# A change to a kernel

A Trainium2 kernel in raw Bass. Each change is traced through the code before it is run; then its result is given, and at the end why.

## The inputs

From the reference program:

~~~python
D_MODEL = 1024
BATCH = 1
SEQ = 512
DEPTH = 2
GRID_W = 64
CTX_LEN = 256
EPS = 1e-6
F_GROUPS = 4
F_GROUP_DIM = D_MODEL // 16
F_WIDTH = F_GROUPS * F_GROUP_DIM
M_HEADS = 4
M_HEAD_DIM = 3 * D_MODEL // 32
M_WIDTH = M_HEADS * M_HEAD_DIM
M_CHUNK = 64
K_CONV = 5
A_HEADS = 4
A_NOPE = 64
A_ROPE = 32
A_V = 3 * D_MODEL // 32
A_WIDTH = A_HEADS * A_V
Q_LORA = D_MODEL // 4
KV_LORA = D_MODEL // 8
Q_BLOCK = 128
ROPE_THETA = 10000.0
MLP_HIDDEN = 4 * D_MODEL
IN_WIDTHS = (F_WIDTH, M_WIDTH, M_WIDTH, M_WIDTH, M_WIDTH, 4 * M_HEADS, Q_LORA, KV_LORA, A_ROPE)
IN_WIDTH = F_WIDTH + 4 * M_WIDTH + 4 * M_HEADS + Q_LORA + KV_LORA + A_ROPE
MIX_WIDTH = F_WIDTH + M_WIDTH + A_WIDTH
N_META = 16
MIX_WIDTH_2 = D_MODEL
FOX_WIDTH = MIX_WIDTH_2 // 2
RET_WIDTH = MIX_WIDTH_2 - FOX_WIDTH
FOX_HEAD_DIM = 64
FOX_HEADS = FOX_WIDTH // FOX_HEAD_DIM
RET_HEADS = 4
RET_HEAD_DIM = RET_WIDTH // RET_HEADS
D_FF = -(-8 * D_MODEL // (3 * 256)) * 256
BLOCK_Q = 128
RET_CHUNK = 128
def setup_inputs(seed=0):
    out = dict(first_inputs(seed))
    for name, value in second_inputs(seed + 1).items():
        if name != "x":
            out[name + "_2"] = value
    return out
def setup_inputs(seed=0):
    import zlib
    import numpy as np
    out = dict(_drawn_inputs(seed))
    spreads = {}
    factors = {'g_norm1': 7.477,
     'g_norm2': 2.779,
     'g_mlstm': 8.0,
     'g_q_norm': 8.0,
     'g_kv_norm': 8.0,
     'ret_gn_2': 4.704,
     'ffn_norm_2': 2.848}
    for name, (base, spread) in spreads.items():
        noise = np.random.default_rng([zlib.crc32(name.encode()), seed]).standard_normal(out[name].shape)
        drawn = base * np.exp(spread * noise) if base else spread * noise
        out[name] = __import__('jax').numpy.asarray(drawn.astype(out[name].dtype))
    for name, factor in factors.items():
        out[name] = (out[name] * factor).astype(out[name].dtype)
    return out
~~~

## The kernel

This version passes the check below. Parts that the changes do not touch are left out, as marked.

~~~python
from contextlib import ExitStack, contextmanager
import numpy as np
import concourse.bass as bass
from concourse import mybir
F32 = mybir.dt.float32
F32R = mybir.dt.float32r
ALU = mybir.AluOpType
ACT = mybir.ActivationFunctionType
AX = mybir.AxisListType
P = 128
D = 1024
KT = D // P
DEPTH = 2
EPS = 1e-6
LAT, CTX = 512, 256
ALL = LAT + CTX
LT, CT = LAT // P, CTX // P
TT = LT + CT
F_GROUP = D // 16
M_HEADS, M_DIM = 4, 3 * D // 32
A_HEADS, A_NOPE, A_ROPE, A_V = 4, 64, 32, 3 * D // 32
A_QK = A_NOPE + A_ROPE
# ... lines 23 to 28 left out
FOX_HEADS, FOX_DIM = 8, 64
RET_HEADS, RET_DIM = 4, 128
FF = 2816 // P
LOG_GAMMA = [float(np.log(1.0 - 2.0 ** (-5 - h))) for h in range(RET_HEADS)]
BLOCK = 8 * P
# ... lines 34 to 39 left out
ROWS = 36
# ... lines 41 to 64 left out
P_BG = P_CONV + DEPTH * 2 * M_HEADS * CONV
P_GQ = P_BG + DEPTH * 2
P_GKV = P_GQ + DEPTH * 2
P_ANORM = P_GKV + DEPTH
P_FNORM = P_ANORM + DEPTH * KT
P_BF = P_FNORM + DEPTH * KT
# ... lines 71 to 77 left out
        self.sem, self.base = sem, 0
    def at(self, n):
        return self.base + n
# ... lines 81 to 91 left out
class Core:
    def __init__(self, nc, ctx, dram):
        self.nc, self.ctx, self.dram = nc, ctx, dram
        self.counters = {}
        def sb(name, shape, dtype=F32):
            return ctx.enter_context(nc.sbuf_tensor(name, shape, dtype))
# ... lines 98 to 103 left out
        self.param = sb("param", [P, P_END])
        self.ones = sb("ones", [P, P])
        self.eps = sb("eps", [P, 1])
# ... lines 107 to 111 left out
        self.done = ctx.enter_context(nc.semaphore("block_done"))
        self.block0 = 0
        self.loaded = 0
        self.free = self.counter("psum_free")
# ... lines 116 to 124 left out
        for l in range(DEPTH):
            first = DEPTH * LAYER1 + l * LAYER2
# ... lines 127 to 132 left out
    def counter(self, name):
        if name not in self.counters:
            self.counters[name] = Counter(self.ctx.enter_context(self.nc.semaphore(name)))
        return self.counters[name]
    def ident(self, n):
        return self.const[0:n, C_IDENT:C_IDENT + n]
    def buf(self, j):
        j %= BUFS
        return self.ps[:, 2 * j:2 * j + 2, :].rearrange("p b n -> p (b n)")
# ... lines 142 to 185 left out
    def buf4(self, j):
        j %= 4
        return self.ps[:, 2 * j:2 * j + 2, :].rearrange("p b n -> p (b n)")
# ... lines 189 to 214 left out
def product(nc, out, weights, acts, tokens, m, row=0, first=True, last=True):
    for c, t0, n in segments(tokens):
        for k, (w, a) in enumerate(zip(weights, acts)):
            ins = nc.tensor.matmul(out[row:row + m, c:c + n], w, a[:, t0:t0 + n],
                                   start=first and k == 0, stop=last and k == len(weights) - 1)
    return ins
def tile_product(nc, out, slots, k, kts, acts, tokens, m=P, first=True, last=True):
# ... lines 222 to 228 left out
def product_parts(nc, out, slots, kts, acts, tokens, m=P, first=True, last=True, before=None):
    for k in range(kts):
        if before is not None:
            before(k)
        ins = tile_product(nc, out, slots, k, kts, acts, tokens, m, first, last)
    return ins
# ... lines 235 to 252 left out
        self.arena, self.at = tensor, start
# ... lines 254 to 264 left out
class Modulation:
    def __init__(self, core, l, first, count, ring, rows, lead=0):
        self.core, self.l, self.first, self.count, self.lead = core, l, first, count, lead
# ... lines 268 to 274 left out
        core, g = self.core, self.base + i
# ... lines 276 to 279 left out
    def feed(self, sp, n=None):
        n, first = self.count if n is None else n, self.fed
# ... lines 282 to 298 left out
        core, g = self.core, self.base + i
# ... lines 300 to 313 left out
        core, v, l = self.core, self.core.nc.vector, self.l
        step = Steps(dve, self.steps)
# ... lines 316 to 320 left out
        for n, (g, scale) in enumerate(((P_G1, 1), (P_G2, 4))):
# ... lines 322 to 327 left out
        core, n = self.core, self.lead
# ... lines 329 to 341 left out
def setup(core):
    nc, dram = core.nc, core.dram
# ... lines 344 to 352 left out
                sp.dma_start(core.param[:], dram["param"]).then_inc(inputs.sem, 16)
# ... lines 354 to 389 left out
class Squares:
    def __init__(self, core, tokens):
        self.core, self.tokens = core, tokens
        self.squared = core.counter("tile_squared")
    def square(self, act, tmp, m, i=None, t=0, inner=0):
        core, n = self.core, self.tokens
# ... lines 396 to 398 left out
    def add(self, pool, tmp, m, i=None, t=0, inner=0, fresh=None):
        core, n = self.core, self.tokens
# ... lines 401 to 403 left out
        dst, src = core.sumsq[:, 0:n], tmp[:, i % 2, 0:n]
# ... lines 405 to 415 left out
class Norm:
    def __init__(self, core, tokens, gains, shifts, groups, h):
        self.core, self.tokens, self.gains, self.shifts, self.groups = core, tokens, gains, shifts, groups
        self.h_hi, self.h_lo = h
        self.summed, self.root, self.inverse, self.made, self.hi, self.ready = (
            core.counter("norm_" + n) for n in ("summed", "root", "inverse", "made", "hi", "ready"))
        self.acc = core.ps[:, 4:6, :].rearrange("p b n -> p (b n)")
    def on_pe(self, pe):
        core = self.core
        pe.wait_ge(core.added.sem, core.added.at(0))
        product(core.nc, self.acc, [core.ones[:]], [core.sumsq[:]], self.tokens, P).then_inc(self.summed.sem, 1)
    def on_act(self, act):
        core, n, groups = self.core, self.tokens, self.groups
        act.wait_ge(self.summed.sem, self.summed.at(1))
        core.nc.scalar.activation(like_psum(core.sumsq[:, 0:n], n), in_psum(self.acc, n), ACT.Sqrt,
                                  bias=core.eps[:, 0:1], scale=1.0 / D).then_inc(self.root.sem, 1)
        for k in range(KT):
            act.wait_ge(self.made.sem, self.made.at(k + 1))
            for t0, t1, c in groups:
# ... lines 435 to 437 left out
                else:
                    ins = core.nc.scalar.activation(self.h_hi[:, k, t0:t1], src, ACT.Identity,
                                                    bias=self.shifts(k, c))
            ins.then_inc(self.hi.sem, 1)
    def on_dve(self, dve, tmp):
        core, n, groups, v = self.core, self.tokens, self.groups, self.core.nc.vector
# ... lines 444 to 472 left out
def plain_norm(core, tokens, gain, to):
    nc = core.nc
    summed, root, steps = core.counter("norm_summed"), core.counter("norm_root"), core.counter("norm_steps")
    acc = core.ps[:, 4:6, :].rearrange("p b n -> p (b n)")
    s = core.sumsq[:, 0:tokens]
    with nc.Block(no_gpsimd_drain=True) as block:
# ... lines 479 to 483 left out
        def _(act):
            act.wait_ge(summed.sem, summed.at(1))
            nc.scalar.activation(s, acc[:, 0:tokens], ACT.Sqrt, bias=core.eps[:, 0:1],
                                 scale=1.0 / D).then_inc(root.sem, 1)
# ... lines 488 to 499 left out
def add_output(core, dve, dst_tile, src, tokens, groups, gate):
    v = core.nc.vector
    for t0, t1, c in groups:
        dst = like_psum(dst_tile[:, t0:t1], tokens)
# ... lines 504 to 509 left out
def out_projection(core, h, mix, tokens, gates, groups, tmp, mod=None):
# ... lines 511 to 514 left out
    with nc.Block(no_gpsimd_drain=True) as block:
# ... lines 516 to 529 left out
        def _(pe):
            free = lambda i: pe.wait_ge(core.free.sem, core.free.at(i + 1))
            acts = lambda k: (h_hi[:, k, :], h_lo[:, k, :])
# ... lines 533 to 535 left out
            for i in range(0 if mix is None else 2, OUT_BLOCKS):
                w = core.arrived(pe, 0, i)
                free(i)
                product_parts(nc, core.buf(i), w, KT, acts, tokens).then_inc(core.done, 1)
        @block.scalar
        def _(act):
            if mod:
                mod.load_rows(act)
            if mix is not None:
                for k in range(KT):
                    nc.scalar.activation(h_hi[:, k, 0:tokens], mix[:, k, 0:tokens], ACT.Copy).then_inc(hi.sem, 1)
# ... lines 547 to 579 left out
def squared_relu_mlp(core, norm, acts, tokens, gates, groups, mods):
# ... lines 581 to 583 left out
    squared = core.counter("hidden_squared")
    hi, ready = core.counter("hidden_hi"), core.counter("hidden_ready")
    sq = Squares(core, tokens)
    with ExitStack() as ctx:
# ... lines 588 to 594 left out
        with nc.Block(no_gpsimd_drain=True) as block:
# ... lines 596 to 613 left out
            def _(pe):
                norm.on_pe(pe)
                with pe.Fori(0, QUARTERS) as t:
                    free = lambda i: pe.wait_ge(core.free.sem, t * per + core.free.at(i + 1))
                    hidden = lambda k: (hid_hi[:, k, :], hid_lo[:, k, :])
                    for b0, kts, src, before in (
                            (0, KT, acts, norm.wait_tile(pe)),
                            (Q_TILES, Q_TILES, hidden, lambda k: pe.wait_ge(ready.sem, t * Q_TILES + ready.at(k + 1)))):
                        for i in range(b0, b0 + 8):
                            w = core.arrived(pe, t, i, per)
                            free(i)
                            product_parts(nc, core.buf(i), w, kts, src, tokens,
                                          before=before if i == b0 else None).then_inc(core.done, 1)
            @block.scalar
            def _(act):
# ... lines 629 to 633 left out
                with act.Fori(0, QUARTERS) as t:
                    for i in range(per):
                        core.part_hi(act, t, i + SPLIT, per)
                        if i < Q_TILES:
# ... lines 638 to 642 left out
                            nc.scalar.activation(r, core.buf(i)[:, 0:tokens], ACT.Relu).then_inc(core.free.sem, 1)
                            act.wait_ge(core.free.sem, t * per + core.free.at(BUFS + i + 1))
                            nc.scalar.activation(r, r, ACT.Square).then_inc(squared.sem, 1)
# ... lines 646 to 649 left out
            def _(dve):
# ... lines 651 to 653 left out
                with dve.Fori(0, QUARTERS) as t:
                    for i in range(per):
                        core.part_lo(dve, t, i + SPLIT, per)
                        if i < Q_TILES:
                            r = tmp[:, i % 2, 0:tokens]
                            dve.wait_ge(squared.sem, t * Q_TILES + squared.at(i + 1))
# ... lines 660 to 684 left out
def swiglu_mlp(core, norm, acts):
# ... lines 686 to 693 left out
    with ExitStack() as ctx:
# ... lines 695 to 698 left out
        with nc.Block(no_gpsimd_drain=True) as block:
# ... lines 700 to 714 left out
            def _(pe):
                norm.on_pe(pe)
                for half in range(HALVES):
                    b0, f0 = half * (n_up + n_down), half * outs
                    def up(t, i):
                        w = core.arrived(pe, t, b0 + i)
                        pe.wait_ge(core.free.sem, t * UNROLL + core.free.at(f0 + i + 1))
                        product_parts(nc, core.buf(i), w, KT, acts, SEQ2,
                                      before=norm.wait_tile(pe) if i == 0 and half == 0 else None
                                      ).then_inc(core.done, 1)
                    def down(t, i):
# ... lines 726 to 730 left out
                        product_parts(nc, core.buf(o), w, H_KT[p], lambda k: (hid_hi[:, k0 + k, :], hid_lo[:, k0 + k, :]),
                                      SEQ2, first=p == 0, last=p == 1,
                                      before=lambda k: pe.wait_ge(ready.sem, ready.at(half * H_TILES + k0 + k + 1))
                                      ).then_inc(core.done, 1)
# ... lines 735 to 737 left out
            def _(act):
                norm.on_act(act)
                for half in range(HALVES):
                    b0, f0 = half * (n_up + n_down), half * outs
                    def pair(t, i):
# ... lines 743 to 745 left out
                        nc.scalar.activation(like_psum(tmp[:, i % 2, :], SEQ2), in_psum(core.buf(0), SEQ2),
# ... lines 747 to 759 left out
            def _(dve):
                v = nc.vector
                norm.on_dve(dve, tmp)
                for half in range(HALVES):
                    b0, f0 = half * (n_up + n_down), half * outs
                    def pair(t, i):
# ... lines 766 to 769 left out
                        v.tensor_tensor(like_psum(s, SEQ2), in_psum(core.buf(0), SEQ2), like_psum(s, SEQ2),
# ... lines 771 to 774 left out
                        v.tensor_tensor(like_psum(s, SEQ2), in_psum(core.buf(1), SEQ2), like_psum(s, SEQ2),
# ... lines 776 to 781 left out
                    def out(t, i):
                        o, p = divmod(i, 2)
                        core.part_lo(dve, t, b0 + n_up + i + SPLIT)
                        if p:
                            core.computed(dve, t, b0 + n_up + i)
                            add_output(core, dve, core.x[:, t * 2 + o, :], core.buf(o), SEQ2, [(0, SEQ2, 0)],
# ... lines 788 to 797 left out
def fourier(core, arena, acts, mix, tokens, norm, l, mod_first, mods):
    nc, dram = core.nc, core.dram
    tiles_of = [(0, LT, 0, LAT)] + ([(LT, TT, LAT, ALL)] if tokens == ALL else [])
    a = Alloc(arena, KT * ALL)
    u, spec = a(2, ALL), a(TT, 4 * P)
    cos = [a(LT, LAT), a(CT, CTX)]
    sin = [a(LT, LAT), a(CT, CTX)]
    mod = Modulation(core, l, mod_first, mods, mix[:, 2:KT, :].rearrange("p k n -> p (k n)")[:, 0:MOD_RING * BLOCK],
                     a(4, BLOCK)) if mods else None
    norm.tmp = a(2, ALL)
    tables = core.counter("tables_in")
# ... lines 809 to 812 left out
    with nc.Block(no_gpsimd_drain=True) as block:
# ... lines 814 to 819 left out
        def _(pool):
            for name, dst in (("cos_lat", cos[0]), ("sin_lat", sin[0]), ("cos_ctx", cos[1]), ("sin_ctx", sin[1])):
                pool.dma_start(dst, dram[name]).then_inc(tables.sem, 16)
        @block.tensor
        def _(pe):
            norm.on_pe(pe)
            product_pair(core, pe, 0, 0, UNROLL, KT, acts, tokens,
# ... lines 827 to 837 left out
            pe.wait_ge(tables.sem, tables.at(64))
            for j in range(2):
                for n, (t0, t1, c0, c1) in enumerate(tiles_of):
                    for t in range(t0, t1):
                        for part, table in enumerate((cos[n], sin[n])):
                            last = nc.tensor.matmul(core.buf(j)[:, c0:c1],
# ... lines 844 to 848 left out
        def _(act):
# ... lines 850 to 854 left out
            for j in range(FOURIER_BLOCKS):
                core.part_hi(act, 0, j + SPLIT)
                core.computed(act, 0, j)
                nc.scalar.activation(u[:, j, 0:tokens], core.buf(j)[:, 0:tokens], ACT.Copy).then_inc(core.free.sem, 1)
            for j in range(2):
                act.wait_ge(token.sem, token.at(j + 1))
                nc.scalar.activation(mix[:, j, 0:tokens], core.buf(j)[:, 0:tokens], ACT.Copy)
# ... lines 862 to 878 left out
    tables.close(64)
# ... lines 880 to 882 left out
def latent_attention(core, arena, acts, l, mix, ctx_queries):
    nc, dram = core.nc, core.dram
    a = Alloc(arena, KT * ALL)
    qt = a(A_HEADS, ALL)
    first, second = a(3, ALL), a(4, ALL)
    cq, ckv = first[:, 0:2, :], first[:, 2:3, :]
    work, rstd = second[:, 0:2, :], second[:, 2:4, :]
    kt, kr = a(A_HEADS, ALL), a(1, ALL)[:, 0, :]
    v = a(TT, A_HEADS * A_V)
    cos, sin = a(1, LAT)[:, 0, :], a(1, LAT)[:, 0, :]
    w_ukv = a(1, A_HEADS * (A_NOPE + A_V))[:, 0, :]
    y = first.rearrange("p a b -> p (a b)").rearrange("p (t n) -> p t n", t=TT)
    probs = second[:, 0:3, :]
    probs_t = a(2, ALL)
    w_uq = probs_t.rearrange("p a b -> p (a b)")[:, 0:BLOCK]
    top, total, inv = a(1, 32)[:, 0, :], a(1, 32)[:, 0, :], a(1, 32)[:, 0, :]
    scale = float(A_QK) ** -0.5
    rot = slice(A_NOPE, A_QK)
    gq, gkv = P_GQ + l * 2, P_GKV + l
    units = [(h, t, 0, TT) for t in range(LT) for h in range(A_HEADS)]
# ... lines 903 to 908 stand in the diff
    summed = core.counter("latent_summed")
    root = core.counter("latent_root")
# ... lines 911 to 918 stand in the diff
    turned = core.counter("probs_turned")
    turned_in = core.counter("turned_probs_copied")
    summed_v = core.counter("attention_ready")
    written = core.counter("attention_written")
    y_turned = core.counter("y_turned")
    y_copied = core.counter("y_copied")
    with nc.Block(no_gpsimd_drain=True) as block:
        @block.sync
        def _(sp):
# ... lines 928 to 936 stand in the diff
        def _(pe):
# ... lines 938 to 947 stand in the diff
            pe.wait_ge(core.free.sem, core.free.at(BUFS + 4))
            pe.wait_ge(normed.sem, normed.at(1))
            pe.wait_ge(lora_in.sem, lora_in.at(32))
# ... lines 951 to 977 stand in the diff
                if u >= 2:
                    pe.wait_ge(expd.sem, expd.at(u - 1))
                out = core.buf(u)
                for c0 in range(s0 * P, s1 * P, 512):
                    c1 = min(c0 + 512, s1 * P)
                    last = nc.tensor.matmul(out[:, c0 - s0 * P:c1 - s0 * P], qt[0:A_QK, h, t * P:(t + 1) * P],
                                            kt[0:A_QK, h, c0:c1], start=True, stop=True)
                last.then_inc(scored.sem, 1)
            def turn(u):
                h, t, s0, s1 = units[u]
                pe.wait_ge(expd.sem, expd.at(u + 1))
                if u >= 1:
                    pe.wait_ge(turned_in.sem, turned_in.at(u))
# ... lines 991 to 993 left out
                last.then_inc(turned.sem, 1)
            def weigh(u):
                h, t, s0, s1 = units[u]
                pe.wait_ge(turned_in.sem, turned_in.at(u + 1))
# ... lines 998 to 1013 left out
            for t in range(qtiles):
                if t >= 2:
                    pe.wait_ge(y_copied.sem, y_copied.at(t - 1))
                for j in range(3):
                    last = nc.tensor.transpose(core.ps[:, t % 2, j * P:(j + 1) * P], y[:, t, j * P:(j + 1) * P],
                                               core.ident(P))
                last.then_inc(y_turned.sem, 1)
        @block.scalar
        def _(act):
            for j in range(3):
                core.part_hi(act, 0, j + SPLIT)
# ... lines 1025 to 1033 stand in the diff
            nc.scalar.activation(kr[A_NOPE:P, :], core.buf(3)[A_NOPE:P, 0:ALL], ACT.Copy).then_inc(core.free.sem, 1)
# ... lines 1035 to 1049 stand in the diff
                if u >= 3:
                    act.wait_ge(turned.sem, turned.at(u - 2))
                nc.scalar.activation(probs[:, u % 3, 0:(s1 - s0) * P], core.buf(u)[:, 0:(s1 - s0) * P], ACT.Exp,
                                     bias=top[:, u:u + 1], accum_out=total[:, u:u + 1]).then_inc(expd.sem, 1)
            exponents(0)
            for u, (h, t, s0, s1) in enumerate(units):
                act.wait_ge(turned.sem, turned.at(u + 1))
                if u >= 2:
                    act.wait_ge(summed_v.sem, summed_v.at(u - 1))
                nc.scalar.activation(probs_t[:, u % 2, 0:(s1 - s0) * P],
                                     core.ps[:, 4:6, :].rearrange("p b n -> p (b n)")[:, 0:(s1 - s0) * P],
                                     ACT.Copy).then_inc(turned_in.sem, 1)
                if u + 1 < len(units):
                    exponents(u + 1)
            for t in range(qtiles):
                act.wait_ge(y_turned.sem, y_turned.at(t + 1))
                nc.scalar.activation(mix[:, 5:8, t * P:(t + 1) * P],
                                     core.ps[:, t % 2, 0:3 * P].rearrange("p (j n) -> p j n", j=3),
                                     ACT.Copy).then_inc(y_copied.sem, 1)
        @block.vector
        def _(dve):
            step = Steps(dve, steps)
# ... lines 1072 to 1082 stand in the diff
                    step(last)
            core.part_lo(dve, 0, LATENT_BLOCKS - 1 + SPLIT)
            dve.wait_ge(root.sem, root.at(2))
# ... lines 1086 to 1103 stand in the diff
            step(nc.vector.tensor_tensor(kr[rot, 0:LAT], kt[rot, 0, 0:LAT], kt[rot, 1, 0:LAT], ALU.add))
            for h in range(A_HEADS - 1):
                step(nc.vector.tensor_copy(kt[rot, h, :], kr[rot, :]))
            nc.vector.tensor_copy(kt[rot, A_HEADS - 1, :], kr[rot, :]).then_inc(rotated.sem, 1)
            def peak_of(u):
                h, t, s0, s1 = units[u]
                dve.wait_ge(scored.sem, scored.at(u + 1))
                nc.vector.tensor_reduce(top[:, u:u + 1], core.buf(u)[:, 0:(s1 - s0) * P], AX.X, ALU.max,
                                        negate=True).then_inc(peak.sem, 1)
            def finish(u):
                h, t, s0, s1 = units[u]
                dve.wait_ge(summed_v.sem, summed_v.at(u + 1))
                nc.vector.tensor_scalar(y[:, t, h * A_V:(h + 1) * A_V], core.ps[:, 6 + u % 2, 0:A_V],
                                        inv[:, u:u + 1], None, ALU.mult).then_inc(written.sem, 1)
            peak_of(0)
            for u in range(len(units)):
                h, t, s0, s1 = units[u]
                if u + 1 < len(units):
                    peak_of(u + 1)
                if u:
                    finish(u - 1)
                dve.wait_ge(expd.sem, expd.at(u + 1))
                step(nc.vector.reciprocal(inv[:, u:u + 1], total[:, u:u + 1]))
            finish(len(units) - 1)
# ... lines 1128 to 1135 stand in the diff
class Mlstm:
    def __init__(self, arena, mix):
        a = self.alloc = Alloc(arena, KT * ALL)
        self.q, self.k = a(M_HEADS, ALL), a(M_HEADS, ALL)
        self.k_tok, self.v = a(TT, M_HEADS * M_DIM), a(TT, M_HEADS, M_DIM + 1)
        self.out_gate = a(TT, M_HEADS * M_DIM)
        self.rows_i, self.rows_f = a(1, ALL)[:, 0, :], a(1, ALL)[:, 0, :]
        self.gain_row = a(1, M_HEADS * M_DIM)[:, 0, :]
        self.decay_rows = a(ROWS, TT)[0:ROWS]
        self.state_m, self.last_m, self.dec = (a(1, TT)[0:ROWS, 0, :] for _ in range(3))
        self.conv = a(2, CONV_IN), a(2, CONV_IN - 4)
        self.b, self.peak, self.w_state = (mix[0:ROWS, k, :] for k in (2, 3, 4))
# ... lines 1148 to 1150 left out
def mlstm_inputs(core, arena, acts, l, m, acc):
    nc, dram = core.nc, core.dram
# ... lines 1153 to 1162 left out
    turned = core.counter("values_turned")
    turned_in = core.counter("values_copied")
# ... lines 1165 to 1170 left out
    bias = P_BG + l * 2
# ... lines 1172 to 1174 left out
    with nc.Block(no_gpsimd_drain=True) as block:
# ... lines 1176 to 1179 left out
        def _(pool):
            pool.dma_start(m.gain_row, dram["g_mlstm"][l]).then_inc(small.sem, 16)
            pool.memset(m.v[:, :, :, M_DIM:M_DIM + 1], 1.0).then_inc(ones_in.sem, 1)
        @block.tensor
        def _(pe):
            def turn(n):
                pe.wait_ge(core.free.sem, core.free.at(BUFS + heads2 + n + 2))
                if n:
                    pe.wait_ge(turned_in.sem, turned_in.at(n))
# ... lines 1189 to 1191 left out
                last.then_inc(turned.sem, 1)
            for j in range(MLSTM_BLOCKS):
                w = core.arrived(pe, 0, j)
                pe.wait_ge(core.free.sem, core.free.at(j + 1))
                product_parts(nc, core.buf(j), w, KT, acts, ALL, M_DIM if j < heads2 else P).then_inc(core.done, 1)
# ... lines 1197 to 1199 left out
            pe.wait_ge(turned_in.sem, turned_in.at(turns))
# ... lines 1201 to 1210 left out
        def _(act):
            for j in range(heads2):
# ... lines 1213 to 1219 left out
                nc.scalar.activation(r[:, 2:2 + LAT], core.buf(j)[0:M_DIM, 0:LAT], ACT.Copy)
                nc.scalar.activation(r[:, LAT + 6:LAT + 6 + CTX], core.buf(j)[0:M_DIM, LAT:ALL],
                                     ACT.Copy).then_inc(core.free.sem, 1)
# ... lines 1223 to 1230 left out
            last = core.buf(heads2)
            nc.scalar.activation(m.rows_i[0:ROWS, :], last[0:ROWS, 0:ALL], ACT.Identity,
                                 bias=core.param[0:ROWS, bias:bias + 1]).then_inc(rows_in.sem, 1)
            nc.scalar.activation(lf, last[F_ROW:F_ROW + ROWS, 0:ALL], ACT.Copy).then_inc(core.free.sem, 1)
            act.wait_ge(core.free.sem, core.free.at(BUFS + heads2 + 1))
            nc.scalar.activation(lf, lf, ACT.Identity, bias=core.param[0:ROWS, bias + 1:bias + 2]).then_inc(rows_in.sem, 1)
# ... lines 1237 to 1240 left out
            step(nc.scalar.activation(m.top, m.top, ACT.Exp, scale=-1.0))
            step(nc.scalar.activation(m.top, m.top, ACT.Ln, bias=core.ones[0:ROWS, 0:1]))
            for n in range(turns):
                core.part_hi(act, 0, heads2 + 1 + n + SPLIT)
                core.computed(act, 0, heads2 + 1 + n)
                if n >= 2:
                    act.wait_ge(turned.sem, turned.at(n - 1))
                dst, src = flat[:, n % 2, 0:ALL], core.buf(heads2 + 1 + n)[:, 0:ALL]
                nc.scalar.activation(dst, src, ACT.Copy if n < 3 else ACT.Sigmoid).then_inc(core.free.sem, 1)
            act.wait_ge(exponents.sem, exponents.at(1))
            for ap, sign in ((m.dec, 1.0), (m.w_state, 1.0), (m.floor, -1.0), (m.w_key, 1.0)):
                step(nc.scalar.activation(ap, ap, ACT.Exp, scale=sign))
        @block.vector
        def _(dve):
            step = Steps(dve, taps)
            step(nc.vector.memset(raw, 0.0))
            def silu(j):
                dst = (m.q if j < M_HEADS else m.k)[0:M_DIM, j % M_HEADS, :]
                dve.wait_ge(gate.sem, gate.at(j + 1))
                for n, (t0, t1, c) in enumerate(((0, LAT, 0), (LAT, ALL, LAT + 4))):
                    s = slice(c, c + t1 - t0)
                    last = nc.vector.tensor_tensor(dst[:, t0:t1], acc[0:M_DIM, j % 2, s], sig[0:M_DIM, j % 2, s],
# ... lines 1263 to 1266 left out
            def run(d, dst, src, t, initial, op):
                rs = slice(ROW0[d], ROW0[d] + M_HEADS)
                o, s = tile(dst[rs, :], t), tile(src[rs, :], t)
# ... lines 1270 to 1272 left out
            def gates_begin():
                dve.wait_ge(made.sem, made.at(heads2))
                for ap in (m.b, m.peak, m.state_m, m.last_m):
# ... lines 1276 to 1278 left out
                for t in range(TT):
                    for d in range(2):
                        last = run(d, m.b, lf, t, 0.0, ALU.add)
                step(last)
                step(v.tensor_tensor(ai, ai, m.b, ALU.subtract))
            def gates_step(i):
                for d in range(2):
                    rs = slice(ROW0[d], ROW0[d] + M_HEADS)
# ... lines 1287 to 1298 left out
            def gates_end():
# ... lines 1300 to 1305 left out
                v.tensor_scalar(m.top, m.peak, -1.0, None, ALU.mult).then_inc(exponents.sem, 1)
            for j in range(heads2):
# ... lines 1308 to 1316 left out
                nc.vector.scalar_tensor_tensor(o, r[:, CONV - 1:CONV - 1 + conv_n], tap(CONV - 1), o, ALU.mult,
                                               ALU.add).then_inc(copied.sem, 1)
# ... lines 1319 to 1323 left out
            for n in range(turns):
# ... lines 1325 to 1330 left out
                dve.wait_ge(turned.sem, turned.at(n + 1))
                by_t = out_t[:, 0:ALL].rearrange("p (t n) -> p t n", t=TT)
                if n >= 3:
                    c = (n - 3) * P
                    nc.vector.tensor_copy(m.out_gate[:, :, c:c + P], by_t).then_inc(turned_in.sem, 1)
# ... lines 1336 to 1342 left out
                last.then_inc(turned_in.sem, 1)
# ... lines 1344 to 1363 left out
def mlstm(core, arena, scratch, m, mix, ctx_out):
    nc, dram = core.nc, core.dram
# ... lines 1366 to 1380 left out
    scale = float(M_DIM) ** -0.5
# ... lines 1382 to 1390 left out
    mean_sq, root, normed = core.counter("mean_squares"), core.counter("head_norm_roots"), core.counter("output_normed")
    gated = core.counter("gates_with_gain")
    turned = core.counter("gate_rows_turned")
# ... lines 1394 to 1397 left out
    scored = core.counter("weighted_scores")
    summed = core.counter("mlstm_sums")
# ... lines 1400 to 1405 left out
    with nc.Block(no_gpsimd_drain=True) as block:
        @block.gpsimd
        def _(pool):
            pool.dma_start(select[0:ROWS, :, :], dram["select"]).then_inc(select_in.sem, 16)
# ... lines 1410 to 1424 left out
        def _(pe):
# ... lines 1426 to 1432 left out
            last.then_inc(turned.sem, 1)
            pe.wait_ge(select_in.sem, select_in.at(16))
            def weigh(u):
# ... lines 1436 to 1446 left out
                if n >= 2:
                    pe.wait_ge(scored.sem, scored.at(n - 1))
# ... lines 1449 to 1452 left out
            def sums(u):
                d, i, t = steps_all[u]
                n = n_out(u)
                pe.wait_ge(scored.sem, scored.at(n + 1))
# ... lines 1457 to 1468 left out
                last.then_inc(summed.sem, 1)
# ... lines 1470 to 1490 left out
            for n, t in enumerate(tiles_done):
                pe.wait_ge(normed.sem, normed.at(n + 1))
# ... lines 1493 to 1497 left out
        def _(act):
            for u in outs:
# ... lines 1500 to 1504 left out
                if n >= 2:
                    act.wait_ge(scored.sem, scored.at(n - 1))
                for h in range(M_HEADS):
                    last = nc.scalar.activation(weight[:, n % 2, h * P:(h + 1) * P],
                                                core.ps[:, n % 2, h * P:(h + 1) * P], ACT.Exp,
                                                bias=per_token[:, t, ROW0[d] + h:ROW0[d] + h + 1])
                last.then_inc(w_exp.sem, 1)
            for n, t in enumerate(tiles_done):
                act.wait_ge(mean_sq.sem, mean_sq.at(n + 1))
                g = ms[:, t * M_HEADS:(t + 1) * M_HEADS]
                nc.scalar.activation(g, g, ACT.Sqrt, bias=core.eps[:, 0:1], scale=1.0 / M_DIM).then_inc(root.sem, 1)
# ... lines 1516 to 1520 left out
        def _(dve):
            step = Steps(dve, chain)
            v = nc.vector
            dve.wait_ge(turned.sem, turned.at(1))
# ... lines 1525 to 1530 left out
            def scored_step(u):
# ... lines 1532 to 1534 left out
                if n >= 2:
                    dve.wait_ge(summed.sem, summed.at(n - 1))
                v.scalar_tensor_tensor(score[:, n % 2, :], core.ps[:, 2 + n % 2, :], scale, weight[:, n % 2, :],
                                       ALU.mult, ALU.mult).then_inc(scored.sem, 1)
# ... lines 1539 to 1611 left out
        last = core.nc.tensor.transpose(out[0:n, t * P:(t + 1) * P], src[:, c:c + n], core.ident(P))
# ... lines 1613 to 1629 left out
def hybrid_mixers(core, arena, acts, norm, l, h_hi, h_lo):
    nc, dram = core.nc, core.dram
# ... lines 1632 to 1649 left out
    cos, sin = a(1, SEQ2)[:, 0, :], a(1, SEQ2)[:, 0, :]
    decay = a(RET_HEADS, SEQ2)
    rv, gate = a(LT + 1, 2, RET_DIM), a(LT + 1, 2, RET_DIM)
    work = a(2, SEQ2)
# ... lines 1654 to 1689 left out
    scored, peak, expd = core.counter("scores_ready"), core.counter("row_max_ready"), core.counter("probs_ready")
    turned, turned_in = core.counter("probs_turned"), core.counter("turned_probs_copied")
# ... lines 1692 to 1694 left out
    tables, rotated = core.counter("tables_in"), core.counter("ret_rotated")
    gate_in, scores_p = core.counter("ret_gate_in"), core.counter("ret_scores")
    weighted, summed = core.counter("ret_weighted"), core.counter("ret_sums")
    copied, moment, root = core.counter("ret_copied"), core.counter("ret_variance"), core.counter("ret_root")
# ... lines 1699 to 1703 left out
    with nc.Block(no_gpsimd_drain=True) as block:
# ... lines 1705 to 1728 left out
        def _(pe):
# ... lines 1730 to 1789 left out
            def ret_score(h, i):
                s, q0, nq, _ = pairs[i]
# ... lines 1792 to 1849 left out
        def _(act):
            norm.on_act(act)
            step = Steps(act, act_chain)
            def forget_gates():
                bias = core.param[0:FOX_HEADS, P_BF + l:P_BF + l + 1]
# ... lines 1855 to 1860 left out
            def evacuate(j):
# ... lines 1862 to 1867 left out
                if part in (0, 1):
                    dst = (fq, fk)[part]
# ... lines 1870 to 1896 left out
            def copy_probs(u):
# ... lines 1898 to 1902 left out
                by_head = lambda ap: ap[:, 0:width].rearrange("p (e n) -> p e n", e=size(u))
                dst = probs_t[:, u % 2, :]
# ... lines 1905 to 1913 left out
            def roots(h):
                act.wait_ge(moment.sem, moment.at(h + 1))
                nc.scalar.activation(var[:, h, :], var[:, h, :], ACT.Sqrt, bias=core.eps[:, 0:1],
                                     scale=1.0 / RET_DIM).then_inc(root.sem, 1)
# ... lines 1918 to 1949 left out
        def _(dve):
# ... lines 1951 to 2003 left out
            def copy_block(j):
                n = to_turn.index(j)
                dve.wait_ge(block_turned.sem, block_turned.at(n + 1))
                if is_v(j):
                    p = fox_part(j)[0]
                    dst = fv[:, :, p * P:(p + 1) * P]
                else:
                    h = ret_part(j)[0]
                    dst = (rv if is_rv(j) else gate)[:, :, h % 2, :]
# ... lines 2013 to 2109 left out
    with core.nc.Block(no_gpsimd_drain=True) as block:
# ... lines 2111 to 2114 left out
def build(nc, dram, stop=None):
    with ExitStack() as ctx:
        core = Core(nc, ctx, dram)
# ... lines 2118 to 2121 left out
        param = core.param
# ... lines 2123 to 2183 left out
def _stream(i):
# ... lines 2185 to 2198 left out
    rot = A_ROPE // 4
    swap = np.concatenate([r(rot, 2 * rot), r(rot), r(3 * rot, 4 * rot), r(2 * rot, 3 * rot)])
# ... lines 2201 to 2237 left out
def _lora(i):
    rot = A_ROPE // 4
    r = np.arange
    swap = np.concatenate([r(rot, 2 * rot), r(rot), r(3 * rot, 4 * rot), r(2 * rot, 3 * rot)])
# ... lines 2242 to 2295 left out
    cos, sin = np.zeros((A_ROPE, LAT)), np.zeros((A_ROPE, LAT))
# ... lines 2297 to 2304 left out
    for d, row in enumerate((FWD, BWD)):
# ... lines 2306 to 2337 left out
    dram = {k: nc.dram_tensor(k + "_dram", v.shape, mybir.dt.from_np(v.dtype), kind="ExternalInput").ap()
            for k, v in arrays.items()}
# ... lines 2340 to 2344 left out
~~~

## The check

Each version is built for the chip and then run in the instruction-level simulator with its race detector on. The run must end, and the outputs must be finite and agree with the reference within bounds. A version can fail by a data race, a semaphore race, a deadlock, NaN or inf, wrong values, a read of memory that it has not written, or a refusal by the build. The simulator fills memory that was never written with NaN and refuses most reads of bytes that still belong to an earlier tile.

## Change 1, to the kernel above

~~~diff
--- before.py
+++ after.py
@@ -903,6 +903,9 @@
     if ctx_queries:
         units += [(h, t, LT, TT) for t in range(LT, TT) for h in range(A_HEADS)]
     qtiles = TT if ctx_queries else LT
+    nq = ALL if ctx_queries else LAT
+    group = lambda h: slice(h * A_ROPE, (h + 1) * A_ROPE)
+    pair_rows = lambda h: slice(h % 2 * A_NOPE, (h % 2 + 1) * A_NOPE)
     tables = core.counter("tables_in")
     steps = core.counter("latent_steps")
     squared = core.counter("latent_squared")
@@ -911,8 +914,10 @@
     lora_in = core.counter("lora_weights_in")
     rotated = core.counter("rotary_keys_ready")
     normed = core.counter("latent_normed")
-    qk_psum = core.counter("qk_products")
-    qk_copied = core.counter("qk_copied")
+    rope_psum, nope_psum = core.counter("q_rope_products"), core.counter("q_nope_products")
+    k_psum, v_psum = core.counter("k_products"), core.counter("v_products")
+    rope_in, rope_ctx_in = core.counter("q_rope_ready"), core.counter("q_rope_context_copied")
+    nope_in, k_in, v_in = core.counter("q_nope_copied"), core.counter("k_copied"), core.counter("v_copied")
     scored = core.counter("scores_ready")
     peak = core.counter("row_max_ready")
     expd = core.counter("probs_ready")
@@ -928,9 +933,9 @@
             core.feed(sp, LATENT_BLOCKS)
         @block.gpsimd
         def _(pool):
-            pool.dma_start(cos[rot, :], dram["rope_cos"]).then_inc(tables.sem, 16)
-            pool.dma_start(sin[rot, :], dram["rope_sin"]).then_inc(tables.sem, 16)
-            pool.dma_start(sin[A_QK:P, :], dram["rope_sin"]).then_inc(tables.sem, 16)
+            for h in range(A_HEADS):
+                pool.dma_start(cos[group(h), :], dram["rope_cos"]).then_inc(tables.sem, 16)
+                pool.dma_start(sin[group(h), :], dram["rope_sin"]).then_inc(tables.sem, 16)
             pool.dma_start(w_uq, dram["w_uq"][l]).then_inc(lora_in.sem, 16)
             pool.dma_start(w_ukv, dram["w_ukv"][l]).then_inc(lora_in.sem, 16)
         @block.tensor
@@ -938,10 +943,10 @@
             for j in range(LATENT_BLOCKS):
                 w = core.arrived(pe, 0, j)
                 pe.wait_ge(core.free.sem, core.free.at(j + 1))
-                product_parts(nc, core.buf(j), w, KT, acts, ALL).then_inc(core.done, 1)
+                product_parts(nc, core.buf(j), w, KT, acts, nq if j < 2 else ALL).then_inc(core.done, 1)
                 if j == 2:
                     pe.wait_ge(squared.sem, squared.at(2))
-                    product(nc, core.buf4(2), [core.ones[:]] * 2, [work[:, 0, :], work[:, 1, :]], ALL,
+                    product(nc, core.buf4(2), [core.ones[:]] * 2, [work[:, 0, :], work[:, 1, :]], nq,
                             P).then_inc(summed.sem, 1)
             pe.wait_ge(squared.sem, squared.at(3))
             product(nc, core.buf4(3), [core.ones[:]], [work[:, 0, :]], ALL, P).then_inc(summed.sem, 1)
@@ -951,27 +956,30 @@
             wq, wkv = w_uq, w_ukv
             main = wq[:, 0:2 * A_HEADS * A_QK].rearrange("p (k n) -> p k n", k=2)
             swap = wq[:, 2 * A_HEADS * A_QK:BLOCK].rearrange("p (k n) -> p k n", k=2)
-            for h in range(A_HEADS):
-                if h == 1:
-                    pe.wait_ge(root.sem, root.at(2))
-                if h >= 2:
-                    pe.wait_ge(qk_copied.sem, qk_copied.at(h - 1))
-                product(nc, core.buf4(2 * h), [main[:, k, h * A_QK:(h + 1) * A_QK] for k in range(2)],
-                        [cq[:, k, :] for k in range(2)], ALL, A_QK)
-                last = product(nc, core.buf4(2 * h + 1), [swap[:, k, h * A_ROPE:(h + 1) * A_ROPE] for k in range(2)],
-                               [cq[:, k, :] for k in range(2)], LAT, A_ROPE, row=A_NOPE)
-                last.then_inc(qk_psum.sem, 1)
+            nope = main.rearrange("p k (h n) -> p k h n", h=A_HEADS)[:, :, :, 0:A_NOPE]
+            rope = main.rearrange("p k (h n) -> p k h n", h=A_HEADS)[:, :, :, A_NOPE:A_QK]
+            queries = [cq[:, k, :] for k in range(2)]
+            product(nc, core.buf4(2), [rope[:, k, :, :] for k in range(2)], queries, nq, P).then_inc(rope_psum.sem, 1)
+            product(nc, core.buf4(0), [nope[:, k, 0:2, :] for k in range(2)], queries, nq, P).then_inc(nope_psum.sem, 1)
+            pe.wait_ge(root.sem, root.at(2))
+            product(nc, core.buf4(3), [swap[:, k, :] for k in range(2)], queries, LAT, P).then_inc(rope_psum.sem, 1)
+            product(nc, core.buf4(1), [nope[:, k, 2:4, :] for k in range(2)], queries, nq, P).then_inc(nope_psum.sem, 1)
             pe.wait_ge(normed.sem, normed.at(2))
-            for h in range(A_HEADS):
-                pe.wait_ge(qk_copied.sem, qk_copied.at(A_HEADS - 1 + h // 2))
-                product(nc, core.buf4(h), [wkv[:, h * A_NOPE:(h + 1) * A_NOPE]], [ckv[:, 0, :]], ALL,
-                        A_NOPE).then_inc(qk_psum.sem, 1)
+            for n in range(2):
+                pe.wait_ge(nope_in.sem, nope_in.at(n + 1))
+                product(nc, core.buf4(n), [wkv[:, 2 * n * A_NOPE:(2 * n + 2) * A_NOPE]], [ckv[:, 0, :]], ALL,
+                        P).then_inc(k_psum.sem, 1)
+            pe.wait_ge(rope_in.sem, rope_in.at(1))
+            if ctx_queries:
+                pe.wait_ge(rope_ctx_in.sem, rope_ctx_in.at(1))
             for t in range(TT):
-                pe.wait_ge(qk_copied.sem, qk_copied.at(A_HEADS + 3 + t // 2 if t < 4 else 2 * A_HEADS + t - 3))
+                if t >= 4:
+                    pe.wait_ge(v_in.sem, v_in.at(t - 3))
                 last = nc.tensor.matmul(core.ps[:, 4 + t % 4, 0:A_HEADS * A_V], ckv[:, 0, t * P:(t + 1) * P],
                                         wkv[:, A_HEADS * A_NOPE:A_HEADS * (A_NOPE + A_V)], start=True, stop=True)
-                last.then_inc(qk_psum.sem, 1)
-            pe.wait_ge(qk_copied.sem, qk_copied.at(2 * A_HEADS + TT))
+                last.then_inc(v_psum.sem, 1)
+            pe.wait_ge(k_in.sem, k_in.at(2))
+            pe.wait_ge(v_in.sem, v_in.at(TT))
             pe.wait_ge(rotated.sem, rotated.at(1))
             def scores(u):
                 h, t, s0, s1 = units[u]
@@ -1025,9 +1033,10 @@
                 core.computed(act, 0, j)
                 if j == 2:
                     act.wait_ge(summed.sem, summed.at(1))
-                nc.scalar.activation(work[:, j % 2, :], core.buf(j)[:, 0:ALL], ACT.Square).then_inc(squared.sem, 1)
-                nc.scalar.activation(first[:, j, :], core.buf(j)[:, 0:ALL], ACT.Copy).then_inc(core.free.sem, 1)
-            nc.scalar.activation(rstd[:, 0, :], core.buf4(2)[:, 0:ALL], ACT.Sqrt, bias=core.eps[:, 0:1],
+                n = nq if j < 2 else ALL
+                nc.scalar.activation(work[:, j % 2, 0:n], core.buf(j)[:, 0:n], ACT.Square).then_inc(squared.sem, 1)
+                nc.scalar.activation(first[:, j, 0:n], core.buf(j)[:, 0:n], ACT.Copy).then_inc(core.free.sem, 1)
+            nc.scalar.activation(rstd[:, 0, 0:nq], core.buf4(2)[:, 0:nq], ACT.Sqrt, bias=core.eps[:, 0:1],
                                  scale=1.0 / Q_LORA).then_inc(root.sem, 1)
             core.part_hi(act, 0, 3 + SPLIT)
             core.computed(act, 0, 3)
@@ -1035,15 +1044,28 @@
             act.wait_ge(summed.sem, summed.at(2))
             nc.scalar.activation(rstd[:, 1, :], core.buf4(3)[:, 0:ALL], ACT.Sqrt, bias=core.eps[:, 0:1],
                                  scale=1.0 / KV_LORA).then_inc(root.sem, 1)
-            act.wait_ge(qk_copied.sem, qk_copied.at(A_HEADS))
-            for h in range(A_HEADS):
-                act.wait_ge(qk_psum.sem, qk_psum.at(A_HEADS + h + 1))
-                nc.scalar.activation(kt[0:A_NOPE, h, :], core.buf4(h)[0:A_NOPE, 0:ALL],
-                                     ACT.Copy).then_inc(qk_copied.sem, 1)
+            def heads_in(n, dst, tokens, factor, done):
+                for h in (2 * n, 2 * n + 1):
+                    last = nc.scalar.activation(dst[0:A_NOPE, h, 0:tokens], core.buf4(n)[pair_rows(h), 0:tokens],
+                                                ACT.Copy, scale=factor)
+                last.then_inc(done.sem, 1)
+            act.wait_ge(nope_psum.sem, nope_psum.at(1))
+            heads_in(0, qt, nq, scale, nope_in)
+            if ctx_queries:
+                act.wait_ge(rope_psum.sem, rope_psum.at(1))
+                for h in range(A_HEADS):
+                    last = nc.scalar.activation(qt[rot, h, LAT:ALL], core.buf4(2)[group(h), LAT:ALL], ACT.Copy,
+                                                scale=scale)
+                last.then_inc(rope_ctx_in.sem, 1)
+            act.wait_ge(nope_psum.sem, nope_psum.at(2))
+            heads_in(1, qt, nq, scale, nope_in)
+            for n in range(2):
+                act.wait_ge(k_psum.sem, k_psum.at(n + 1))
+                heads_in(n, kt, ALL, 1.0, k_in)
             for t in range(TT):
-                act.wait_ge(qk_psum.sem, qk_psum.at(2 * A_HEADS + t + 1))
+                act.wait_ge(v_psum.sem, v_psum.at(t + 1))
                 nc.scalar.activation(v[:, t, :], core.ps[:, 4 + t % 4, 0:A_HEADS * A_V],
-                                     ACT.Copy).then_inc(qk_copied.sem, 1)
+                                     ACT.Copy).then_inc(v_in.sem, 1)
             def exponents(u):
                 h, t, s0, s1 = units[u]
                 act.wait_ge(peak.sem, peak.at(u + 1))
@@ -1072,11 +1094,12 @@
             for j in range(LATENT_BLOCKS - 1):
                 core.part_lo(dve, 0, j + SPLIT)
             dve.wait_ge(root.sem, root.at(1))
-            step(nc.vector.reciprocal(rstd[:, 0, :], rstd[:, 0, :]))
+            step(nc.vector.reciprocal(rstd[:, 0, 0:nq], rstd[:, 0, 0:nq]))
             dve.wait_ge(core.free.sem, core.free.at(BUFS + 2))
             for j in range(2):
-                last = nc.vector.scalar_tensor_tensor(cq[:, j, :], cq[:, j, :], core.param[:, gq + j:gq + j + 1],
-                                                      rstd[:, 0, :], ALU.mult, ALU.mult)
+                last = nc.vector.scalar_tensor_tensor(cq[:, j, 0:nq], cq[:, j, 0:nq],
+                                                      core.param[:, gq + j:gq + j + 1], rstd[:, 0, 0:nq], ALU.mult,
+                                                      ALU.mult)
                 if j:
                     last.then_inc(normed.sem, 1)
                 else:
@@ -1086,18 +1109,18 @@
             step(nc.vector.reciprocal(rstd[:, 1, :], rstd[:, 1, :]))
             nc.vector.scalar_tensor_tensor(ckv[:, 0, :], ckv[:, 0, :], core.param[:, gkv:gkv + 1],
                                            rstd[:, 1, :], ALU.mult, ALU.mult).then_inc(normed.sem, 1)
-            dve.wait_ge(tables.sem, tables.at(48))
+            dve.wait_ge(tables.sem, tables.at(32 * A_HEADS))
             dve.wait_ge(normed.sem, normed.at(2))
+            dve.wait_ge(rope_psum.sem, rope_psum.at(1))
+            step(nc.vector.scalar_tensor_tensor(work[:, 1, 0:LAT], core.buf4(2)[:, 0:LAT], scale, cos, ALU.mult,
+                                                ALU.mult))
+            dve.wait_ge(rope_psum.sem, rope_psum.at(2))
+            step(nc.vector.scalar_tensor_tensor(work[:, 0, 0:LAT], core.buf4(3)[:, 0:LAT], scale, sin, ALU.mult,
+                                                ALU.mult))
             for h in range(A_HEADS):
-                dve.wait_ge(qk_psum.sem, qk_psum.at(h + 1))
-                main, swap = core.buf4(2 * h), core.buf4(2 * h + 1)
-                step(nc.vector.tensor_scalar(qt[0:A_QK, h, :], main[0:A_QK, 0:ALL], scale, None, ALU.mult))
-                step(nc.vector.scalar_tensor_tensor(work[rot, 0, 0:LAT], swap[rot, 0:LAT], scale, sin[rot, :],
-                                                    ALU.mult, ALU.mult))
-                step(nc.vector.tensor_tensor(work[rot, 1, 0:LAT], qt[rot, h, 0:LAT], cos[rot, :], ALU.mult))
-                nc.vector.tensor_tensor(qt[rot, h, 0:LAT], work[rot, 0, 0:LAT], work[rot, 1, 0:LAT],
-                                        ALU.add).then_inc(qk_copied.sem, 1)
-                dve.wait_ge(qk_copied.sem, qk_copied.at(h + 1))
+                last = nc.vector.tensor_tensor(qt[rot, h, 0:LAT], work[group(h), 0, 0:LAT], work[group(h), 1, 0:LAT],
+                                               ALU.add)
+            last.then_inc(rope_in.sem, 1)
             swapped = slice(A_QK, P)
             step(nc.vector.tensor_tensor(kt[rot, 0, 0:LAT], kr[rot, 0:LAT], cos[rot, :], ALU.mult))
             step(nc.vector.tensor_tensor(kt[rot, 1, 0:LAT], kr[swapped, 0:LAT], sin[swapped, :], ALU.mult))
@@ -1128,8 +1151,9 @@
             steps.close(step.n)
     core.close(LATENT_BLOCKS, 4)
     n = len(units)
-    for s, k in ((tables, 48), (lora_in, 32), (rotated, 1), (squared, 3), (summed, 2), (root, 2), (normed, 2), (qk_psum, 2 * A_HEADS + TT),
-                 (qk_copied, 2 * A_HEADS + TT), (scored, n), (peak, n), (expd, n), (turned, n), (turned_in, n),
+    for s, k in ((tables, 32 * A_HEADS), (lora_in, 32), (rotated, 1), (squared, 3), (summed, 2), (root, 2), (normed, 2),
+                 (rope_psum, 2), (nope_psum, 2), (k_psum, 2), (v_psum, TT), (rope_in, 1),
+                 (rope_ctx_in, 1 if ctx_queries else 0), (nope_in, 2), (k_in, 2), (v_in, TT), (scored, n), (peak, n), (expd, n), (turned, n), (turned_in, n),
                  (summed_v, n), (written, n), (y_turned, qtiles), (y_copied, qtiles)):
         s.close(k)
 ORDER = (tuple(range(LT, TT)) + tuple(range(LT)), tuple(reversed(range(TT))))
~~~

### Trace

1. The diff, hunk by hunk.
   - Names: `nq` (768 or 512), `group(h)` (32 rows), `pair_rows(h)` (64 rows).
   - Counters: `qk_psum`/`qk_copied` are replaced by four product counters and five copy counters.
   - gpsimd: eight table DMAs into all 128 rows of `cos`/`sin`.
   - PE, blocks 0, 1 and the query sum of squares use `nq` tokens.
   - PE: the per-head q products become rope in `buf4(2)`, nope in `buf4(0)`/`buf4(1)`, swap in `buf4(3)`; k uses two products, v is regated.
   - ACT: `work`, `first`, `rstd` are narrowed to `nq`. ACT then copies q nope, q rope context, k, v.
   - DVE: narrowed norm, two 128-row rotary products, four adds, table wait 128.
   - Close list.

2. Tables. Four heads times two DMAs times 16 gives 128, equal to `32 * A_HEADS` in both the wait and the close. Keys still read `cos[rot]` (64..95, group 2) and `sin[swapped]` (96..127, group 3). Each group holds the same 32-row table, so the key rotation gets the old values. The wait is for the full total, which matches the rule in the Trainium skill, "DMA: Bandwidth & Descriptors", that only the full count means all data landed.

3. Does narrowing leave something unwritten that is read? With `nq`=512, columns 512..767 of `cq`, `rstd[:,0]` and `qt` stay unwritten. The sums read `work` 0:nq, the norm reads 0:nq, the q products run over `nq` or `LAT`, and units have t < LT = 4, so `qt` is read up to column 512. Block j=2 writes `work[:,0,0:768]` before the ALL-wide sum reads it. `y` aliases `first`, but `finish` writes each tile before its transpose. Nothing unwritten is reached. PSUM columns for 512 tokens start at 0, as the removed `swap[rot, 0:LAT]` read after a `LAT` product also required.

4. Weight shapes. `main` is [128, 2, 384] split into [128, 2, 4, 96]; `rope[:, k, :, :]` is [128, 4, 32], 128 columns ordered h*32+i; `nope[:, k, 0:2, :]` is [128, 2, 64], 128 columns. Output rows are 128 with `m=P`. `swap[:, k, :]` is 1024-768=256 over 2 = 128 columns, also h*32+i. A stationary operand with two strided free dims is new here. An operand carries step/count pairs for later dims, so the hardware form exists; whether the builder's shape check flattens it is not printed. That remains a small risk.

5. Banks at the first q products. Scores reuse `buf(u)` after `expd.at(u - 1)`, so `BUFS` is 2 and `buf` covers banks 0..3.
   - Rope writes banks 4,5: ACT's Sqrt read them, root 1, then DVE, normed 1, which PE awaits.
   - Nope 0 writes banks 0,1 after `core.free.at(BUFS + 4)`, all four evacuations.
   - Swap writes bank 6 after `root.at(2)`, the Sqrt read of banks 6,7.
   - Nope 1 writes banks 2,3, last used by block 3 and freed.
   No unordered reuse appears.

6. Can ACT and DVE collide in bank 4 or 5? DVE reads `core.buf4(2)[:, 0:LAT]`, columns 0..511, which is bank 4 only. ACT reads `[group(h), LAT:ALL]`, bank 5 only. The PSUM page of the Trainium skill ("PSUM — Partial Sum Buffer") makes a collision a matter of bank and quadrant, and these are separate banks. PE has finished both segments by `rope_psum` 1, since its increment sits on the final matmul and matmuls complete in program order.

7. k products. n=0 writes banks 0,1 after `nope_in.at(1)`, n=1 writes banks 2,3 after `nope_in.at(2)`. Each increment is on the second head's copy and ACT is a strict FIFO. k rows: columns 128n..128n+127 of `wkv` are heads 2n and 2n+1, and `pair_rows` picks 0..63 or 64..127. Correct placement.

8. v products. t=0..3 write banks 4..7. Bank 4 and bank 6 were read by DVE before `rope_in`; bank 5's context half is guarded by `rope_ctx_in` when it exists; bank 7's last read was before root 2. t=4 awaits `v_in.at(1)`, t=5 awaits `v_in.at(2)`. Then `k_in` 2 and `v_in` 6 cover banks 0..3 and 4..7 for scores, turns and sums.

9. DVE. `work[:,1]` was read by PE's first sum and `work[:,0]` by the second; root 2 follows both. Both products are inside `step`, which pairs completion with a wait, before the adds read them. Could the adds break the quadrant rule? Both inputs start at 32h, the same quadrant; the output starts at 64. Starts 0, 32, 64, 96 with 32 rows fit. Shifted outputs already occur in `kr[swapped]` to `kt[rot]`. Each `scalar_tensor_tensor` has one PSUM input and one SBUF input, within the one-PSUM-tensor rule.

10. Only the fourth add increments `rope_in`. Are the first three covered? VectorE's queue is strict FIFO and the next op does not start until the pipe empties, and the reader is PE, which waits for the last add. The same shape stands in `silu` and in the `run` loop feeding `step(last)`, but the FIFO is the argument. No DVE instruction rereads `qt`.

11. Removed waits. DVE's `qk_psum` waits also ordered `kr` (written by ACT). Now `rope_psum.at(1)` comes from PE after free BUFS+4, whose last increment is the `kr` copy; root 2 is later in ACT too. PE's `qt` reads: nope via `nope_in` 2, rope via `rope_in`, context via `rope_ctx_in`. `kt`: `k_in` and `rotated`. `v`: `v_in`. All are awaited before `scores`.

12. ACT operands. Reading PSUM rows 64..127 into SBUF rows 0..63 is a partition shift; the mLSTM code reads `last[F_ROW:F_ROW + ROWS]` into `lf` similarly. `ACT.Copy` with `scale=factor` is new in `latent_attention`; ACTIVATE computes func(scale*in+bias), so q nope is scaled once, q context rope once, and latent rope through the STT scalar once. Values match the old formula.

13. Deadlock. ACT waits nope 1, rope 1, nope 2, k 1, k 2, v in PE's issue order; PE's waits on `nope_in` 1 and 2 are met before ACT asks for k 1. DVE waits tables, normed 2, rope 1, rope 2, none dependent on v. No cycle.

14. Closing. Totals: `rope_psum` 2, `nope_psum` 2, `k_psum` 2, `v_psum` 6, `rope_in` 1, `nope_in` 2, `k_in` 2, `v_in` 6, `rope_ctx_in` 1 or 0. All match. The body of `close` is left out, so a zero argument cannot be checked. Seven more semaphore names net; the total cannot be formed.

15. Weighing. No ordered-access gap, bad count or wrong value was found. The riskiest new access is v's write over banks 4..7, closed by `pe.wait_ge(rope_in.sem, rope_in.at(1))` and the `rope_ctx_in` wait. The residual doubt is a build refusal of the three-dimensional weights. The forecast is a pass.

Verdict before the run: it passes the check (chance of passing: 86 in 100).

### Result

The version was refused by the build.

~~~text
AssertionError: matmul: the stationary operand (lhsT) lowers to [[24500, 128], [96, 4], [1, 32]], which must be a [K, M] pattern with exactly one free dimension (got 3 dims including the partition dim); slice or rearrange lhsT so its free dims merge (the compiler back end: "RHS AP can only have one free dimension")
  line 2162, in build: latent_attention(core, arena, acts, l, mix, not last)
  line 941, in latent_attention: @block.tensor
  line 962, in _: product(nc, core.buf4(2), [rope[:, k, :, :] for k in range(2)], queries, nq, P).then_inc(rope_psum.sem, 1)
  line 218, in product: ins = nc.tensor.matmul(out[row:row + m, c:c + n], w, a[:, t0:t0 + n],
~~~

## Trying a fix

Step 4 named this doubt: in the `rope` weights, `[96, 4], [1, 32]` are four heads, stride `A_QK`, and `A_ROPE` columns, which cannot merge. `nope` would be refused likewise. Loading both packed supplies one free dimension and keeps the 128-column products; splitting products by head would not.

~~~diff
--- before.py
+++ after.py
@@ -937,5 +937,13 @@
                 pool.dma_start(cos[group(h), :], dram["rope_cos"]).then_inc(tables.sem, 16)
                 pool.dma_start(sin[group(h), :], dram["rope_sin"]).then_inc(tables.sem, 16)
-            pool.dma_start(w_uq, dram["w_uq"][l]).then_inc(lora_in.sem, 16)
+            for k in range(2):
+                src = dram["w_uq"][l][:, k * A_HEADS * A_QK:(k + 1) * A_HEADS * A_QK].rearrange(
+                    "p (h n) -> p h n", h=A_HEADS)
+                for c0, n0, n1 in ((0, 0, A_NOPE), (2 * A_HEADS * A_NOPE, A_NOPE, A_QK)):
+                    width = A_HEADS * (n1 - n0)
+                    dst = w_uq[:, c0 + k * width:c0 + (k + 1) * width].rearrange("p (h n) -> p h n", h=A_HEADS)
+                    pool.dma_start(dst, src[:, :, n0:n1]).then_inc(lora_in.sem, 16)
+            pool.dma_start(w_uq[:, 2 * A_HEADS * A_QK:BLOCK],
+                           dram["w_uq"][l][:, 2 * A_HEADS * A_QK:BLOCK]).then_inc(lora_in.sem, 16)
             pool.dma_start(w_ukv, dram["w_ukv"][l]).then_inc(lora_in.sem, 16)
         @block.tensor
@@ -953,16 +961,17 @@
             pe.wait_ge(core.free.sem, core.free.at(BUFS + 4))
             pe.wait_ge(normed.sem, normed.at(1))
-            pe.wait_ge(lora_in.sem, lora_in.at(32))
+            pe.wait_ge(lora_in.sem, lora_in.at(96))
             wq, wkv = w_uq, w_ukv
-            main = wq[:, 0:2 * A_HEADS * A_QK].rearrange("p (k n) -> p k n", k=2)
+            nope = wq[:, 0:2 * A_HEADS * A_NOPE].rearrange("p (k n) -> p k n", k=2)
+            rope = wq[:, 2 * A_HEADS * A_NOPE:2 * A_HEADS * A_QK].rearrange("p (k n) -> p k n", k=2)
             swap = wq[:, 2 * A_HEADS * A_QK:BLOCK].rearrange("p (k n) -> p k n", k=2)
-            nope = main.rearrange("p k (h n) -> p k h n", h=A_HEADS)[:, :, :, 0:A_NOPE]
-            rope = main.rearrange("p k (h n) -> p k h n", h=A_HEADS)[:, :, :, A_NOPE:A_QK]
             queries = [cq[:, k, :] for k in range(2)]
-            product(nc, core.buf4(2), [rope[:, k, :, :] for k in range(2)], queries, nq, P).then_inc(rope_psum.sem, 1)
-            product(nc, core.buf4(0), [nope[:, k, 0:2, :] for k in range(2)], queries, nq, P).then_inc(nope_psum.sem, 1)
+            product(nc, core.buf4(2), [rope[:, k, :] for k in range(2)], queries, nq, P).then_inc(rope_psum.sem, 1)
+            product(nc, core.buf4(0), [nope[:, k, 0:2 * A_NOPE] for k in range(2)], queries, nq,
+                    P).then_inc(nope_psum.sem, 1)
             pe.wait_ge(root.sem, root.at(2))
             product(nc, core.buf4(3), [swap[:, k, :] for k in range(2)], queries, LAT, P).then_inc(rope_psum.sem, 1)
-            product(nc, core.buf4(1), [nope[:, k, 2:4, :] for k in range(2)], queries, nq, P).then_inc(nope_psum.sem, 1)
+            product(nc, core.buf4(1), [nope[:, k, 2 * A_NOPE:4 * A_NOPE] for k in range(2)], queries, nq,
+                    P).then_inc(nope_psum.sem, 1)
             pe.wait_ge(normed.sem, normed.at(2))
             for n in range(2):
@@ -1152,5 +1161,5 @@
     core.close(LATENT_BLOCKS, 4)
     n = len(units)
-    for s, k in ((tables, 32 * A_HEADS), (lora_in, 32), (rotated, 1), (squared, 3), (summed, 2), (root, 2), (normed, 2),
+    for s, k in ((tables, 32 * A_HEADS), (lora_in, 96), (rotated, 1), (squared, 3), (summed, 2), (root, 2), (normed, 2),
                  (rope_psum, 2), (nope_psum, 2), (k_psum, 2), (v_psum, TT), (rope_in, 1),
                  (rope_ctx_in, 1 if ctx_queries else 0), (nope_in, 2), (k_in, 2), (v_in, TT), (scored, n), (peak, n), (expd, n), (turned, n), (turned_in, n),
~~~

Each rope or nope operand becomes 128 adjacent columns in the same head order. Five w_uq loads fill columns 0..511, 512..767 and 768..1023; with w_ukv they give 96, used in the wait and the close. New risks are the sliced DRAM view, whose two-dimensional shape is likely but unprinted, and a fault hidden behind the refusal, such as the close by zero. A pass is more likely than not. Chance of passing: 84 in 100.

The patched version passed the check.

The run confirms that the packed `nope` and `rope` slices build and that 96 on `lora_in` is reached; the patched version was not run on a chip. The forecast's likely two-dimensional view of `dram["w_uq"][l]`, a guess at left-out lines, held. The patch cures the fault for the check and keeps the 128-column products. It gives up the single `w_uq` load for five. No other printed place needs mending.

## Why change 1 failed

The rule comes from the build's message: a stationary operand must be a [K, M] pattern with exactly one free dimension. Two free dims that each count more than one merge only if the outer step equals the inner step times the inner count. In the refused `rope` weights the outer step is 96 and that product is 32. Before the change, `main[:, k, h * A_QK:(h + 1) * A_QK]` took each head whole, as one contiguous run, so nothing had to merge. `swap[:, k, :]` and the `wkv` slices are single runs too.

On a chip. The build refuses this version, so no program exists and nothing reaches a chip.

The trace in hindsight. Step 4 stood at the right place. It saw two strided free dims, then went from operands having step/count pairs for later dims to "the hardware form exists" and left the builder's check as "a small risk". That general description of operands does not say what a stationary operand may be. The step did not ask whether the dims merge, which the head stride against the length of each slice answers, for `nope` as well as for `rope`. Step 15 did name the residual doubt, but ranked v's bank write as the riskiest access and forecast a pass.

Step 10 leaned on the pipe emptying between VectorE ops. The Trainium skill, "VectorE: DVE Perf Modes", warns that this drain is no data-visibility fence and that an op that is not held starts earlier, so the step's argument is weaker than stated. The patched version keeps those adds and the single `rope_in` increment, and the race detector accepted them. Step 13 says that ACT waits in PE's issue order, but PE issues the rope product before the first nope product and ACT waits for them the other way round. PE issues both with no wait between them, so this makes no deadlock. The close by zero that step 14 could not check stands unchanged in the patched version, which passed. The table count in step 2 and the bank orders in steps 5 and 8 hold.

To carry over. When a matmul's weights change from one contiguous slice to a slice across heads, write out the step and count of each free dim and check that they merge into one. For a stationary operand of a matmul without `perf_mode=DoubleRow`, as here, the builder refuses the rest.
